# A change to a kernel

A Trainium2 kernel in raw Bass. Each change is traced through the code before it is run; then its result is given, and at the end why.

## The inputs

From the reference program:

~~~python
D_MODEL = 1024
BATCH = 1
SEQ = 256
DEPTH = 2
N_A_LAYERS = DEPTH // 2
N_B_LAYERS = DEPTH - N_A_LAYERS
LRU_WIDTH = D_MODEL
LRU_HEADS = 8
LRU_BLOCK = LRU_WIDTH // LRU_HEADS
CONV_WIDTH = 4
LRU_C = 8.0
HEAD_DIM = 64
N_HEADS = D_MODEL // HEAD_DIM
N_KV_GROUPS = 4
HEADS_PER_GROUP = N_HEADS // N_KV_GROUPS
CMP_BLOCK = 32
CMP_STRIDE = 16
CMP_HIDDEN = 256
SLC_BLOCK = 64
SLC_TOPK = 16
N_LOCAL_BLOCKS = 2
WINDOW = 512
Q_BLOCK = 128
ROPE_THETA = 10000.0
FFN_HIDDEN = ((8 * D_MODEL // 3 + 255) // 256) * 256
EPS = 1e-6
NEG = -1e30
FORCE = 1e30
HGRN_HEADS = 4
HGRN_HEAD_DIM = 128
HGRN_WIDTH = HGRN_HEADS * HGRN_HEAD_DIM
HGRN_CHUNK = 64
SB_HEADS = 8
SB_HEAD_DIM = 64
SB_WIDTH = SB_HEADS * SB_HEAD_DIM
SB_BLOCK = 128
FFN_DIM = 3584
N_EXPERTS = 8
TOP_K = 2
RMS_EPS = 1e-6
IN_WIDTH = 4 * HGRN_WIDTH + 3 * SB_WIDTH + 2 * D_MODEL
_drawn_inputs = setup_inputs
def setup_inputs(seed=0):
    out = dict(first_inputs(seed))
    for name, value in second_inputs(seed + 1).items():
        if name != "x":
            out[name + "_2"] = value
    return out
def setup_inputs(seed=0):
    import zlib
    import numpy as np
    out = dict(_drawn_inputs(seed))
    spreads = {}
    factors = {'a_norm': 3.064,
     'a_gate_b': 8.0,
     'kv_norm': 5.099,
     'k_norm': 5.017,
     'cmp_pos': 5.136,
     'cmp_b1': 6.709,
     'cmp_b2': 5.374,
     'b_norm': 6.486,
     'b_gate_b': 8.0,
     'q_norm': 6.794,
     'mix_norm_2': 5.081,
     'hgrn_lb_logits_2': 4.311,
     'hgrn_out_norm_2': 6.547,
     'ffn_norm_2': 9.887,
     'final_norm_2': 7.449}
    for name, (base, spread) in spreads.items():
        noise = np.random.default_rng([zlib.crc32(name.encode()), seed]).standard_normal(out[name].shape)
        drawn = base * np.exp(spread * noise) if base else spread * noise
        out[name] = __import__('jax').numpy.asarray(drawn.astype(out[name].dtype))
    for name, factor in factors.items():
        out[name] = (out[name] * factor).astype(out[name].dtype)
    return out
~~~

## The kernel

This version passes the check below. Parts that the changes do not touch are left out, as marked.

~~~python
from contextlib import ExitStack
import numpy as np
import concourse.bass as bass
from concourse import mybir
F32 = mybir.dt.float32
F32R = mybir.dt.float32r
I32 = mybir.dt.int32
U8 = mybir.dt.uint8
ACT = mybir.ActivationFunctionType
ALU = mybir.AluOpType
AX = mybir.AxisListType
P = 128
S = 256
M = S // P
D = 1024
KD = D // P
EPS = 1e-6
NEG = -1e30
SLOT = 4096
HD, NH, NG = 64, 16, 4
# ... lines 21 to 29 left out
FB = 512
# ... lines 31 to 33 left out
E = 8
GIVE_BANKS = [5, 6, 7, 2]
ITEMS = 12
MIN_ITEMS = 2 * S // P
NBB = F_B // FB
# ... lines 39 to 115 left out
    def take(self, eng):
        self.n += 1
        eng.wait_ge(self.filled, self.n)
        return self.banks[(self.n - 1) % len(self.banks)]
def weight_plan():
    plan, fills = {}, [0, 0, 0]
# ... lines 122 to 126 left out
        plan[key] = (s, fills[s])
# ... lines 128 to 131 left out
        plan[name] = [((nxt + kind) % 3, fills[(nxt + kind) % 3]) for kind in range(3)]
# ... lines 133 to 152 left out
    for layer in range(2):
# ... lines 154 to 164 left out
def build(nc, A, out, dbg=None):
    plan, order = weight_plan()
    ctx = ExitStack()
    with ctx:
        def sbuf(name, shape, dt=F32, stack=ctx):
            return stack.enter_context(nc.sbuf_tensor(name, shape, dt))
        def sem(name):
            return ctx.enter_context(nc.semaphore(name))
        x = sbuf("x", [P, M, D])
        xn = sbuf("xn", [P, M, D])
        with ExitStack() as st:
            uT = sbuf("uT", [P, KD, S], stack=st)
            raw = sbuf("raw", [P, 3, SLOT], stack=st)
        uh = sbuf("uh", [P, KD, S], F32R)
        raw_low = sbuf("raw_low", [P, 3, SLOT], F32R)
        const = sbuf("const", [P, CONST_F32.shape[1]])
# ... lines 181 to 186 stand in the diff
        def col(name, i=0, n=1):
            return cols[:, COL[name] + i:COL[name] + i + n]
        with ExitStack() as st:
# ... lines 190 to 198 left out
        with ExitStack() as st:
            wh = sbuf("wh", [P, 3, SLOT], F32R, stack=st)
            wl = sbuf("wl", [P, 3, SLOT], F32R, stack=st)
            with ExitStack() as inner:
                xmh = sbuf("xmh", [P, KD, P], F32R, stack=inner)
                xml = sbuf("xml", [P, KD, P], F32R, stack=inner)
                xg = sbuf("xg", [P, D], stack=inner)
# ... lines 206 to 209 left out
            hb = sbuf("hb", [P, FB], stack=st)
            hh = sbuf("hh", [P, FB], F32R, stack=st)
            hl = sbuf("hl", [P, FB], F32R, stack=st)
# ... lines 213 to 219 stand in the diff
            qn = sbuf("qn", [P, M, D], stack=st)
            tmp_a = sbuf("tmp_a", [P, D], stack=st)
            tmp_b = sbuf("tmp_b", [P, D], stack=st)
# ... lines 223 to 232 left out
            qT = sbuf("qT", [P, NH, S], stack=st)
# ... lines 234 to 269 left out
        rt = uT[:, 3:6, :].rearrange("p a b -> p (a b)")
        R_, at = {}, 0
        for name, w in [("logit", M * E), ("above", M * E * E), ("equal", M * E * E), ("rank", M * E), ("sel", 3 * E), ("pos", 3 * E),
# ... lines 273 to 279 stand in the diff
        pick, pickw = uT[:, 0:1, :].rearrange("p a (m t) -> p (a m) t", m=M), uT[:, 1:2, :].rearrange("p a (m t) -> p (a m) t", m=M)
# ... lines 281 to 288 stand in the diff
        bc_in = sem("bc_in")
        x_in = sem("x_in")
        w2_in, masks_in, wr_in, ye_in, final_in = sem("w2_in"), sem("masks_in"), sem("wr_in"), sem("ye_in"), sem("final_in")
        q_zeroed, o_filled, o_read = sem("q_zeroed"), sem("o_filled"), sem("o_read")
        kvc_out, kvc_in = sem("kvc_out"), sem("kvc_in")
        stage = sem("stage")
        dve_order, act_order = sem("dve_order"), sem("act_order")
        v_filled, v_read = sem("v_filled"), sem("v_read")
        a_filled, a_read = sem("a_filled"), sem("a_read")
        s_filled, s_read = sem("s_filled"), sem("s_read")
        norm_sq, norm_ms, norm_rt, norm_xn = sem("norm_sq"), sem("norm_ms"), sem("norm_rt"), sem("norm_xn")
# ... lines 300 to 305 left out
        first_high, first_low = sem("first_high"), sem("first_low")
# ... lines 307 to 316 left out
        sel_ready, lmax_ready, lexp_ready = sem("sel_ready"), sem("lmax_ready"), sem("lexp_ready")
        wh_full = [sem(f"wh_full{s}") for s in range(3)]
        wl_full = [sem(f"wl_full{s}") for s in range(3)]
# ... lines 320 to 329 stand in the diff
        out_ready, out_sent = sem("out_ready"), sem("out_sent")
        block = ctx.enter_context(nc.Block())
        marks = {}
        half_used = {}
        freed = {}
        class Side:
# ... lines 336 to 347 left out
            def barrier(self, name):
                self.n += 1
                marks[name] = self.n
                self.eng.drain().then_inc(stage, 1)
                self.eng.wait_ge(stage, 3 * self.n)
            def see(self, s, by=1):
                self.counts[s.name] = self.counts.get(s.name, 0) + by
                self.eng.wait_ge(s, self.counts[s.name])
            def link(self, ins, order):
                self.counts["order"] = self.counts.get("order", 0) + 1
                ins.then_inc(order, 1)
                self.eng.wait_ge(order, self.counts["order"])
# ... lines 360 to 363 left out
        def half_view(layer, q, store=raw):
# ... lines 365 to 370 left out
        MOE_B, MOE_U = 12 + NBB, 24 + 2 * NBB
# ... lines 372 to 374 left out
        def load_rows(eng, g):
            at = 0
            for name, r in ROWS[g]:
                eng.dma_start(rowbuf[at:at + r, g, :], flat_view(A[name]).rearrange("(r q) -> r q", q=P)).then_inc(rows_in[g], 16)
                at += r
        @block.tensor
        def _(pe):
# ... lines 382 to 665 left out
            def mixer(layer):
                norm(split="normalised")
                tiles = {t: ("mix_in", layer, t) for t in range(11)}
# ... lines 669 to 707 left out
                def sb_keep(h):
# ... lines 709 to 717 left out
                    mm(ps[:, b, S:S + P], ident, C("neg_not_before"), start=False, stop=True).then_inc(a_filled, 1)
# ... lines 719 to 790 left out
                for t in range(2):
                    for c in range(2):
                        half_natural(me.v, Q_OUT + 2 * t + c)
                    released(("mix_out", layer, t), me.v)
                drained(me.v)
            me.barrier("mix0")
# ... lines 797 to 803 stand in the diff
            turned = []
            for j in range(4):
                ring = (me.v, me.a)[j % 2]
# ... lines 807 to 812 left out
            pe.wait_ge(wr_in, 16)
# ... lines 814 to 823 left out
            mm(ps[:, b, 0:3 * E], C("before"), R_["sel"], start=True, stop=False)
            mm(ps[:, b, E:3 * E].rearrange("p (a e) -> p a e", e=E), C("one"), sel[:, 0:1, :].to_broadcast([P, 2, E]),
               start=False, stop=False)
            mm(ps[:, b, 2 * E:3 * E], C("one"), sel[:, 1, :], start=False, stop=True).then_inc(v_filled, 1)
# ... lines 828 to 836 stand in the diff
                    t = tr(ps[:, 5 + k // 4, (k % 4) * P:(k % 4 + 1) * P], xg[:, k * P:(k + 1) * P], ident)
                t.then_inc(picked, 1)
            def turn_weighted():
# ... lines 840 to 843 left out
            def give_back():
                pe.wait_ge(pickT_ready, 1)
                pe.wait_ge(hl_ready, MOE_U + NBB * n)
                pe.wait_ge(ye_taken, n + 1)
                pe.wait_ge(ye_half, 1)
                for m in range(M):
                    for half in range(2):
                        mm(ps[:, GIVE_BANKS[2 * m + half], :], pickT[:, m * P:(m + 1) * P],
                           ye[:, half * FB:(half + 1) * FB], start=True, stop=True).then_inc(put_done, 1)
# ... lines 853 to 859 left out
            def item(it, last=False):
                B, U = it * NBB + MOE_B, it * NBB + MOE_U
# ... lines 862 to 864 left out
                step(B + (NBB - 1), U + (NBB - 1), mid=turn_weighted if last else lambda: turn_tokens(it))
                if last:
                    turn(U + (NBB - 1), FB)
# ... lines 868 to 879 stand in the diff
            pe.wait_ge(items_ready, 1)
            n = pe.value_load(rti[0:1, 0:1], min_val=MIN_ITEMS, max_val=ITEMS)
            with pe.Fori(0, n - 1) as it:
# ... lines 883 to 885 left out
        def _(act):
# ... lines 887 to 891 left out
            def high_parts(g, off):
                for j in range(4):
                    b = me.s.take(act)
                    for kk_ in range(2):
                        k = 2 * j + kk_
                        dst = xh[:, k, :] if g != "mix_norm_2" else uh[:, k, :]
                        t = fn(dst, ps[:, b, kk_ * S:(kk_ + 1) * S], ACT.Copy, scale=col(g, off + k))
                    t.then_inc(norm_h, 1)
            def norm(g=None, ready=None):
                for m in range(M):
                    fn(xn[:, m, :], x[:, m, :], ACT.Square, accum_out=small[:, m:m + 1]).then_inc(norm_sq, 1)
                me.see(norm_ms)
                fn(small[:, 4:6], small[:, 2:4], ACT.Sqrt).then_inc(norm_rt, 1)
# ... lines 905 to 915 left out
            norm([(uT, "a_norm", 0)], ready=lambda: act.wait_ge(v_read, 1))
            me.see(lam_abs)
            fn(lam[:, 1, :], lam[:, 0, :], ACT.Exp, scale=-1.0).then_inc(lam_exp, 1)
            for f in range(KD):
# ... lines 920 to 922 left out
                act.nop().then_inc(a_read, 1)
            act.nop().then_inc(ri_ready, 1)
# ... lines 925 to 928 left out
            fn(th[:], th[:], ACT.Sqrt, scale=-1.0).then_inc(sq_ready, 1)
# ... lines 930 to 933 left out
            act.nop().then_inc(yg_ready, 1)
# ... lines 935 to 938 left out
            def high(name, kind, b, U, n):
# ... lines 940 to 942 left out
                fn(wh[:, kind, 0:n], raw[:, s, 0:n], ACT.Copy).then_inc(wh_full[kind], 1)
            def arrived_first(name, kind):
                s, f = plan[name][kind]
                act.wait_ge(slot_full[s], 16 * (f + 1))
            def silu(u, w, root=1.0):
                act.wait_ge(g_done, u + 1)
                wait(h_ready, u)
                fn(sg[:, 0:w], ps[:, 0, 0:w], ACT.Silu, scale=root).then_inc(sg_ready, 1)
            def high_h(u, w):
                act.wait_ge(t_done, u + 1)
                wait(d_done, u)
                fn(hh[:, 0:w], ps[:, 2, 0:w], ACT.Copy).then_inc(hh_ready, 1)
            def ffn(name, g, off):
# ... lines 956 to 960 left out
                fn(wh[:, 0, 0:n], raw[:, plan[name][0][0], 0:n], ACT.Copy).then_inc(first_high, 1)
                fn(wh[:, 0, n:], raw[:, plan[name][0][0], n:], ACT.Copy).then_inc(wh_full[0], 1)
                high(name, 1, 0, U0, SLOT)
                for m in range(M):
                    fn(xn[:, m, :], x[:, m, :], ACT.Square, accum_out=small[:, m:m + 1]).then_inc(norm_sq, 1)
                me.see(norm_ms)
                fn(small[:, 4:6], small[:, 2:4], ACT.Sqrt).then_inc(norm_rt, 1)
# ... lines 968 to 989 left out
            for t in range(3):
                b = me.a.take(act)
                fn(kvn[:, 1, t * 512:(t + 1) * 512], ps[:, b, :], ACT.Copy).then_inc(a_read, 1)
                if t == 0:
                    marks["kvc_a"] = me.a.n
                if t == 2:
                    act.wait_ge(a_read, me.a.n)
                    act.nop().then_inc(kvn_ready, 1)
            def root(n, rows=P):
                me.see(ms_ready)
                fn(stat[0:rows, 1, 0:n], stat[0:rows, 0, 0:n], ACT.Sqrt).then_inc(root_ready, 1)
            for _ in range(2 * M):
                root(NG)
            for t in range(2):
                b = me.a.take(act)
                fn(qn[:, 1, t * 512:(t + 1) * 512], ps[:, b, :], ACT.Copy).then_inc(a_read, 1)
            act.wait_ge(a_read, me.a.n)
            act.nop().then_inc(qn_ready, 1)
            for m in range(M):
                root(NH)
            b = me.a.take(act)
# ... lines 1011 to 1017 stand in the diff
                    c0 = NCMP + w * S + m * P
                    fn(kT[:, :, c0:c0 + P], ps[:, b, :].rearrange("p (g t) -> p g t", g=NG), ACT.Copy).then_inc(a_read, 1)
            b = me.a.take(act)
# ... lines 1021 to 1026 stand in the diff
                    for p0 in (0, HD):
                        heads = qT[p0:p0 + HD, 8 * j:8 * j + 8, m * P:(m + 1) * P].rearrange("p (c a) t -> p c a t", a=2)
                        t = fn(heads[:, :, p0 // HD, :], ps[p0:p0 + HD, b, :].rearrange("p (c t) -> p c t", c=4), ACT.Copy)
# ... lines 1030 to 1040 left out
            def turned(i, m):
                b = me.a.take(act)
                n = 2 * (m + 1) * P
                fn(pT[:, i % 2, 0:n], ps[:, b, 0:n], ACT.Copy).then_inc(a_read, 1)
                b = me.a.take(act)
                fn(pcT[0:NCMP, i % 2, :], ps[0:NCMP, b, 0:P], ACT.Copy).then_inc(a_read, 1)
# ... lines 1047 to 1054 left out
            me.barrier("ffn1")
            ffn("ffn1", "f_norm", KD)
            def mixer(layer):
                def high_half(q):
                    arrived(act, half_key(layer, q))
                    if q >= 2:
                        act.wait_ge(*half_used[layer, q - 2])
                    fn(wmh[:, q % 2], half_view(layer, q), ACT.Copy).then_inc(mh_ready, 1)
# ... lines 1063 to 1078 left out
                act.nop().then_inc(qh_ready, 1)
# ... lines 1080 to 1089 left out
                for c in range(4):
                    b = me.a.take(act)
                    fn(sqT[:, c, :], ps[:, b, 0:S], ACT.Copy, scale=HD ** -0.5).then_inc(a_read, 1)
# ... lines 1093 to 1103 left out
                for i in range(HALVES):
# ... lines 1105 to 1108 left out
                    dst, c0 = dests[j]
                    b = me.a.take(act)
                    fn(dst[:, :, c0 + c * HW:c0 + (c + 1) * HW], ps[:, b, :].rearrange("p (m n) -> p m n", m=M),
                       ACT.Copy).then_inc(a_read, 1)
# ... lines 1113 to 1125 left out
                fn(small[:, 24:32], small[:, 16:24], ACT.Sqrt).then_inc(ort_ready, 1)
                high_half(Q_OUT)
                high_half(Q_OUT + 1)
                for m in range(M):
                    b = me.a.take(act)
                    fn(oaT[:, :, m * P:(m + 1) * P], ps[:, b, :].rearrange("p (k t) -> p k t", k=4), ACT.Copy).then_inc(a_read, 1)
                for j in range(4):
                    b = me.s.take(act)
                    fn(uh[:, 2 * j:2 * j + 2, :].rearrange("p k t -> p (k t)"), ps[:, b, :], ACT.Copy).then_inc(norm_h, 1)
# ... lines 1135 to 1138 left out
            me.barrier("ffn2")
# ... lines 1140 to 1142 left out
            me.barrier("moe")
            for j in (1, 3):
                b = me.a.take(act)
                for kk_ in range(2):
# ... lines 1147 to 1167 stand in the diff
                t.then_inc(xh_ready, 1)
            def item(it, last=False):
                U = it * NBB + MOE_U
# ... lines 1171 to 1187 left out
                if last:
                    act.wait_ge(pickT_done, 1)
                    fn(pickT, ps[:, 7, 0:S], ACT.Copy).then_inc(pickT_ready, 1)
                    high_h(u, FB)
                    fn(small[:, 40:41], small[:, 2:3], ACT.Sqrt)
                    act.wait_ge(d_done, u + 1)
# ... lines 1194 to 1200 stand in the diff
            high("moe", 1, 1, MOE_U + 1, SLOT)
            act.wait_ge(items_ready, 1)
            n = act.value_load(rti[0:1, 0:1], min_val=MIN_ITEMS, max_val=ITEMS)
# ... lines 1204 to 1206 left out
            for m in range(M):
                me.see(x_final)
                fn(xn[:, 1, :], x[:, m, :], ACT.Square, accum_out=small[:, m:m + 1]).then_inc(fin_sq, 1)
                me.see(fin_ms)
                fn(small[:, 4 + m:5 + m], small[:, 2 + m:3 + m], ACT.Sqrt).then_inc(fin_rt, 1)
        @block.vector
        def _(dve):
# ... lines 1214 to 1216 left out
            def norm(g=None):
                me.norms += 1
                me.see(norm_sq, M)
                v.tensor_scalar(small[:, 2:4], small[:, 0:2], 1.0 / D, EPS, ALU.mult, ALU.add).then_inc(norm_ms, 1)
                me.see(norm_rt)
                link(v.reciprocal(small[:, 6:8], small[:, 4:6]))
                for m in range(M):
                    v.tensor_scalar(xn[:, m, :], x[:, m, :], small[:, 6 + m:7 + m], None, ALU.mult).then_inc(norm_xn, 1)
                if g is None:
                    return
                for j in (0, 2):
# ... lines 1228 to 1232 left out
                    t.then_inc(v_read, 1)
# ... lines 1234 to 1242 left out
            def residual(t, m):
                b = me.v.take(dve)
                xs = x[:, m, t * 512:(t + 1) * 512]
                v.tensor_tensor(xs, xs, ps[:, b, :], ALU.add).then_inc(v_read, 1)
            def columns(g):
                b = me.v.take(dve)
                v.tensor_copy(cols[:, g * P:g * P + ROWS_USED[g]], ps[:, b, 0:ROWS_USED[g]]).then_inc(v_read, 1)
            columns(0)
            dve.wait_ge(v_read, me.v.n)
# ... lines 1252 to 1271 left out
            for f in range(KD):
                b = me.v.take(dve)
                v.tensor_copy(zp[:, f, CONV - 1:], ps[:, b, 0:S]).then_inc(v_read, 1)
                dve.wait_ge(v_read, me.v.n)
# ... lines 1276 to 1283 left out
            v.tensor_tensor(rg[:], rg[:], lam[:, 7, :].unsqueeze(2).to_broadcast([P, KD, S]), ALU.mult).then_inc(la_ready, 1)
# ... lines 1285 to 1302 left out
            def low(name, kind, B, n):
                dve.wait_ge(wh_full[kind], B + 1)
                v.tensor_tensor(wl[:, kind, 0:n], raw[:, plan[name][kind][0], 0:n], wh[:, kind, 0:n].bitcast(F32),
                                ALU.subtract).then_inc(wl_full[kind], 1)
# ... lines 1307 to 1315 left out
            def low_h(u, w):
                dve.wait_ge(hh_ready, u + 1)
                v.tensor_tensor(hl[:, 0:w], ps[:, 2, 0:w], hh[:, 0:w].bitcast(F32), ALU.subtract).then_inc(hl_ready, 1)
# ... lines 1319 to 1324 left out
            def ffn(name, g, off):
# ... lines 1326 to 1329 left out
                v.tensor_tensor(wl[:, 0, 0:n], raw[:, plan[name][0][0], 0:n], wh[:, 0, 0:n].bitcast(F32),
                                ALU.subtract).then_inc(first_low, 1)
# ... lines 1332 to 1475 left out
            def mixer(layer):
# ... lines 1477 to 1572 left out
                def collect(j, lv):
                    if lv == 128:
                        b = me.v2.take(dve)
                        v.tensor_copy(sx[:].rearrange("p h t -> p (h t)"), ps[:, b, :]).then_inc(v_read, 1)
                        dve.wait_ge(v_read, me.v2.n)
                        return
                    mask = lmask[:, j * P:(j + 1) * P].unsqueeze(1).to_broadcast([P, 4, P])
                    for hp in range(2):
                        b = me.v2.take(dve)
                        v.copy_predicated(sd[:, 2 * hp:2 * hp + 2].rearrange("p a m t -> p (a m) t"), mask,
                                          ps[:, b, :].rearrange("p (n t) -> p n t", n=4)).then_inc(v_read, 1)
                    dve.wait_ge(v_read, me.v2.n)
                me.v2.n = me.v.n
                levels = [0] + LEVELS + [64, 128]
                def softplus(h):
# ... lines 1588 to 1593 left out
                    v.tensor_tensor(diag, diag, C("before").unsqueeze(1).to_broadcast([P, 2, P]), ALU.mult).then_inc(sp_ready, 1)
                k = 0
                low_half(8)
                for i in range(HALVES):
                    if 9 + i < Q_OUT:
                        low_half(9 + i)
                    if i in LEVEL_AT:
# ... lines 1601 to 1604 left out
                        dve.nop().then_inc(level_ready, 1)
                        k += 1
                        if k < len(levels):
                            exponents(levels[k])
                            dve.nop().then_inc(decay_ready, 1)
# ... lines 1610 to 1619 left out
                def gated_branch(dst, m, half):
                    cs = slice(half * 512, half * 512 + 512)
                    b = me.v.take(dve)
                    return v.tensor_tensor(dst[:, m, cs], ps[:, b, :], dst[:, m, cs], ALU.mult).then_inc(v_read, 1)
                me.see(gates_on)
                gated_branch(sgb, 0, 0)
                for m in range(M):
                    b = me.v.take(dve)
                    v.tensor_copy(oa[:, m, :], ps[:, b, :]).then_inc(v_read, 1)
                dve.wait_ge(v_read, me.v.n)
# ... lines 1630 to 1634 left out
                dve.nop().then_inc(oms_ready, 1)
# ... lines 1636 to 1642 left out
                v.tensor_tensor(o8, o8, small[:, 32:40].unsqueeze(2).to_broadcast([P, 8, P]), ALU.mult).then_inc(oa_ready, 1)
# ... lines 1644 to 1647 left out
                def low_sum(half):
                    for j in (2 * half, 2 * half + 1):
# ... lines 1650 to 1652 left out
                        v.tensor_tensor(two(ul), ps[:, b, :], two(uh).bitcast(F32), ALU.subtract).then_inc(s_read, 1)
                for half in range(2):
                    for m in range(M):
                        gated_branch(sga, m, half)
                        dve.wait_ge(v_read, me.v.n)
# ... lines 1658 to 1662 left out
                for q in range(4):
                    b = me.v.take(dve)
                    xs = x[:, :, q * HW:(q + 1) * HW]
                    v.tensor_tensor(xs, xs, ps[:, b, :].rearrange("p (m n) -> p m n", m=M), ALU.add).then_inc(v_read, 1)
# ... lines 1667 to 1670 left out
            me.barrier("ffn2")
# ... lines 1672 to 1674 left out
            me.barrier("moe")
            for j in (0, 2):
                b = me.v.take(dve)
                for kk_ in range(2):
# ... lines 1679 to 1687 stand in the diff
            link(v.memset(R_["sel"][:, M * E:], 0.0))
            per_m = lambda name: R_[name].rearrange("p (m e) -> p m e", m=M)
            lm = R_["logit"].rearrange("p (m e) -> p m e", m=M)
            gt8, eq8 = (R_[k].rearrange("p (m e f) -> p m e f", m=M, e=E) for k in ("above", "equal"))
# ... lines 1692 to 1696 left out
            equal = R_["equal"].rearrange("p (m n) -> p m n", m=M)
            link(v.tensor_tensor(equal, equal, C("lower_e").unsqueeze(1).to_broadcast([P, M, E * E]), ALU.mult))
            link(v.tensor_tensor(R_["above"], R_["above"], R_["equal"], ALU.add))
# ... lines 1700 to 1728 stand in the diff
            link(v.tensor_scalar(R_["more"], count, P + 0.5, None, ALU.is_gt))
            link(v.memset(R_["tiles"][:, 0:1], 1.0))
            link(v.tensor_tensor(R_["tiles"], R_["tiles"], R_["more"], ALU.add))
            link(v.tensor_tensor_scan(R_["upto"], R_["ones"], R_["tiles"], 0.0, ALU.mult, ALU.add))
            by_item = [P, ITEMS, E]
            past = R_["past"].rearrange("p (i e) -> p i e", e=E)
            v.tensor_tensor(R_["start"], R_["upto"], R_["tiles"], ALU.subtract)
            link(v.tensor_tensor(past, C("iota_i").unsqueeze(2).to_broadcast(by_item), R_["upto"].unsqueeze(1).to_broadcast(by_item),
                                 ALU.is_ge))
            link(v.tensor_reduce(R_["expert"], past, AX.X, ALU.add))
# ... lines 1739 to 1750 stand in the diff
                                 R_["start"].unsqueeze(1).to_broadcast([P, M, E]), ALU.add))
            link(v.tensor_tensor(R_["flat"], R_["flat"], R_["sel"][:, 0:M * E], ALU.mult))
            v.tensor_reduce(R_["high"], flat, AX.X, ALU.max)
            link(v.tensor_reduce(R_["both"], flat, AX.X, ALU.add))
# ... lines 1755 to 1761 stand in the diff
            v.tensor_tensor(per_m("is_high"), flat, over_e(R_["high"]), ALU.is_equal)
            link(v.tensor_reduce(R_["sum"], w, AX.X, ALU.add))
            v.tensor_scalar(R_["tail"], R_["upto"][:, E - 1:E], -float(P), float(P - 1), ALU.mult, ALU.add)
            link(v.reciprocal(R_["sum"], R_["sum"]))
            v.tensor_scalar(R_["rel"], R_["high"], R_["tail"], None, ALU.add)
            link(v.tensor_tensor(w, w, over_e(R_["sum"]), ALU.mult))
            v.tensor_scalar(R_["in_tail"], R_["rel"], -0.5, None, ALU.is_gt)
# ... lines 1769 to 1771 left out
            v.tensor_tensor(R_["step_back"], R_["rows"][:, 2:4], R_["rows"][:, 0:2], ALU.subtract)
            link(v.tensor_reduce(R_["w_low"], w, AX.X, ALU.add))
            link(v.tensor_tensor(R_["step_back"], R_["step_back"], R_["in_tail"], ALU.mult))
            v.tensor_tensor(R_["w_given"], R_["w_high"], R_["in_tail"], ALU.mult)
            link(v.tensor_tensor(R_["rows"][:, 2:4], R_["rows"][:, 2:4], R_["step_back"], ALU.subtract))
            link(v.tensor_tensor(R_["w_given"], R_["w_high"], R_["w_given"], ALU.subtract))
            def take_rows(it, halves=(0, 1)):
                dve.wait_ge(d_done, it * NBB + MOE_U + NBB)
# ... lines 1780 to 1784 left out
                    t = v.tensor_scalar(pickw[:, m, :], C("iota_slot"), R_["rel"][:, m:m + 1], R_["w_high"][:, m:m + 1],
                                        ALU.is_equal, ALU.mult)
# ... lines 1787 to 1796 left out
            def item(it, last=False):
                B, U = it * NBB + MOE_B, it * NBB + MOE_U
# ... lines 1799 to 1806 left out
                if last:
                    step(1)
                    dve.wait_ge(xg_in, n * 16)
                    v.tensor_copy(idx[:, 4:6], R_["rows"][:, 2:4]).then_inc(given_rows, 1)
# ... lines 1811 to 1815 left out
                if not last:
                    low("moe", 0, B + NBB, SLOT)
                hidden(u, FB)
                if not last:
                    low_tokens(it + 2)
# ... lines 1821 to 1828 stand in the diff
                    step(NBB, before=lambda: take_rows(it))
            low("moe", 0, MOE_B + 1, SLOT)
            hidden(MOE_U, FB)
            low("moe", 1, MOE_B + 1, SLOT)
# ... lines 1833 to 1845 left out
            for m in range(M):
                me.see(fin_sq)
                v.tensor_scalar(small[:, 2 + m:3 + m], small[:, m:m + 1], 1.0 / D, EPS, ALU.mult, ALU.add).then_inc(fin_ms, 1)
# ... lines 1849 to 1853 left out
        def _(sp_eng):
            sy = sp_eng
            sy.dma_start(x[:], A["x"].rearrange("a (m p) d -> p (a m) d", p=P)).then_inc(x_in, 16)
            sy.dma_start(const[:], A["const_f32"]).then_inc(const_in, 16)
# ... lines 1858 to 1861 left out
            def fill(s, src, k, w, free=None):
                if free or held[s]:
                    sy.wait_ge(*(free or held[s]))
                sy.dma_start(raw[:, s, 0:k * w].rearrange("p (k n) -> p k n", k=k), src).then_inc(slot_full[s], 16)
# ... lines 1866 to 1890 left out
                        ffn_tiles("ffn2", A["dense_w_gate_2"][0], A["dense_w_up_2"][0], A["dense_w_down_2"][0])
# ... lines 1892 to 1929 left out
            def one(kind, w, e, B, cs):
                src = w[bass.ds(e, 1), :, cs, :] if kind == 2 else w[bass.ds(e, 1), :, :, cs]
                sy.wait_ge(wl_full[kind], B)
# ... lines 1933 to 1940 left out
            def item(it, last=False):
                B = it * NBB + MOE_B
# ... lines 1943 to 1964 left out
        def _(po):
            load_rows(po, 1)
            for name, (at, w) in BC.items():
                po.dma_start(bc[:, at:at + w], flat_view(A[name]).partition_broadcast(P)).then_inc(bc_in, 16)
            po.wait_ge(stage, 3 * marks["nsa"])
# ... lines 1970 to 1975 stand in the diff
            po.wait_ge(kvc_out, 16)
            for kv in range(2):
                for g in range(NG):
                    r = (kv * NG + g) * NCMP
                    for half in range(2):
# ... lines 1981 to 1994 stand in the diff
                nc.gpsimd.memset(sd[:], 0.0).then_inc(pool_set, 1)
                po.wait_ge(pool_set, 3 * layer + 2)
# ... lines 1997 to 2023 stand in the diff
_INS = ["x", "a_norm", "a_w_in", "a_conv_w", "a_conv_b", "a_gate_w", "a_gate_b", "a_lambda", "a_w_out", "kv_norm",
        "kv_w", "k_norm", "cmp_pos", "cmp_w1", "cmp_b1", "cmp_w2", "cmp_b2", "b_norm", "b_w_in", "b_gate_b", "q_norm",
        "b_w_out", "f_norm", "f_w_in", "f_w_out", "mix_norm_2", "w_in_2", "hgrn_lb_logits_2", "hgrn_out_norm_2",
        "w_branch_hgrn_2", "w_branch_sb_2", "w_out_2", "ffn_norm_2", "dense_w_gate_2", "dense_w_up_2",
# ... lines 2028 to 2040 left out
~~~

## The check

Each version is built for the chip and then run in the instruction-level simulator with its race detector on. The run must end, and the outputs must be finite and agree with the reference within bounds. A version can fail by a data race, a semaphore race, a deadlock, NaN or inf, wrong values, a read of memory that it has not written, or a refusal by the build. The simulator fills memory that was never written with NaN and refuses most reads of bytes that still belong to an earlier tile.

## Change 1, to the kernel above

~~~diff
--- before.py
+++ after.py
@@ -181,6 +181,7 @@
         cols = sbuf("cols", [P, 2 * P])
         bc = sbuf("bc", [P, BC_W])
         small = sbuf("small", [P, 64])
+        wr = bc[:, 0:KD * E]
         def C(name, rows=P):
             a, w = CONSTS[name]
             return const[0:rows, a:a + w]
@@ -213,7 +214,6 @@
             ye = sbuf("ye", [P, D], stack=st)
             rti = sbuf("rti", [1, 16], I32, stack=st)
             idx = sbuf("idx", [P, 6], I32, stack=st)
-            wr = sbuf("wr", [P, KD * E], stack=st)
         with ExitStack() as st:
             ubT = sbuf("ubT", [P, KD, S], stack=st)
             kvn = sbuf("kvn", [P, M, 6 * NG * HD], stack=st)
@@ -273,7 +273,7 @@
                         ("tiles", E), ("more", E), ("ones", E), ("upto", E), ("start", E), ("past", ITEMS * E), ("expert", ITEMS),
                         ("flat", M * E), ("high", M), ("both", M), ("rows", 4), ("scaled", M * E), ("neg_max", M), ("exp", M * E),
                         ("weight", M * E), ("sum", M), ("is_high", M * E), ("w_low", M), ("w_high", M), ("tail", 1), ("rel", M),
-                        ("in_tail", M), ("w_given", M), ("step_back", M)]:
+                        ("in_tail", M), ("w_given", M), ("step_back", M), ("root_of", M)]:
             R_[name] = rt[:, at:at + w]
             at += w
         sel = R_["sel"].rearrange("p (m e) -> p m e", e=E)
@@ -281,8 +281,7 @@
         pickT = uT[:, 2, :]
         ps = ctx.enter_context(nc.psum_tensor("ps", [P, 8, 512], F32))
         kv_scratch = nc.dram_tensor("kv_scratch", [S, 512], F32, kind="Internal").ap()
-        xg_rows = nc.dram_tensor("xg_rows", [(ITEMS + 1) * P, D], F32, kind="Internal").ap()
-        ye_rows = nc.dram_tensor("ye_rows", [ITEMS * P, D], F32, kind="Internal").ap()
+        item_rows = nc.dram_tensor("item_rows", [(ITEMS + 1) * P, D], F32, kind="Internal").ap()
         slot_full = [sem(f"slot_full{s}") for s in range(3)]
         const_in = sem("const_in")
         rows_in = [sem(f"rows_in{i}") for i in range(2)]
@@ -320,10 +319,10 @@
         g_done, u_done, t_done, d_done = sem("g_done"), sem("u_done"), sem("t_done"), sem("d_done")
         sg_ready, h_ready, hh_ready, hl_ready, d_added = (
             sem("sg_ready"), sem("h_ready"), sem("hh_ready"), sem("hl_ready"), sem("d_added"))
-        pick_ready, picked, xh_ready, xl_ready = sem("pick_ready"), sem("picked"), sem("xh_ready"), sem("xl_ready")
+        pick_ready, picked, xh_ready, xl_ready, xh_first = sem("pick_ready"), sem("picked"), sem("xh_ready"), sem("xl_ready"), sem("xh_first")
         pickw_ready, pickT_done, pickT_ready, put_done = sem("pickw_ready"), sem("pickT_done"), sem("pickT_ready"), sem("put_done")
         items_ready, rows_known, rows_gone, xg_in = sem("items_ready"), sem("rows_known"), sem("rows_gone"), sem("xg_in")
-        zeroed, zero_sent = sem("zeroed"), sem("zero_sent")
+        zero_sent = sem("zero_sent")
         ye_taken, ye_half, ye_out = sem("ye_taken"), sem("ye_half"), sem("ye_out")
         given_rows, rows_back, rows_added, x_final = sem("given_rows"), sem("rows_back"), sem("rows_added"), sem("x_final")
         fin_sq, fin_ms, fin_rt = sem("fin_sq"), sem("fin_ms"), sem("fin_rt")
@@ -797,7 +796,6 @@
             mixer(0)
             me.barrier("ffn2")
             ffn("ffn2")
-            pe.wait_ge(zero_sent, 32)
             me.barrier("mix1")
             mixer(1)
             me.barrier("moe")
@@ -828,9 +826,8 @@
             def gather():
                 for k in range(KD):
                     o = ps[:, 5 + k // 4, (k % 4) * P:(k % 4 + 1) * P]
-                    mm(o, xn[:, 0, k * P:(k + 1) * P], pick[:, 0, :], start=True, stop=False)
-                    t = mm(o, xn[:, 1, k * P:(k + 1) * P], pick[:, 1, :], start=False, stop=True)
-                t.then_inc(picked, 1)
+                    mm(o, x[:, 0, k * P:(k + 1) * P], pick[:, 0, :], start=True, stop=False)
+                    mm(o, x[:, 1, k * P:(k + 1) * P], pick[:, 1, :], start=False, stop=True).then_inc(picked, 1)
             def turn_tokens(it):
                 pe.wait_ge(xg_in, 16 * it + 16)
                 for k in range(KD):
@@ -868,12 +865,12 @@
                     down(B + (NBB - 1), U + (NBB - 1), FB, begin=False)
                     give_back()
                 else:
-                    pe.wait_ge(xh_ready, it + 2)
+                    pe.wait_ge(xh_ready, it + 1)
                     pe.wait_ge(xl_ready, it + 2)
                     step(B + NBB, U + NBB, end=True)
             pe.wait_ge(pick_ready, 1)
             gather()
-            pe.wait_ge(xh_ready, 1)
+            pe.wait_ge(xh_first, KD)
             pe.wait_ge(xl_ready, 1)
             gate_up(0, MOE_B, MOE_U, 0, FB, parts=True, hi=xmh, lo=xml)
             gate_up(1, MOE_B, MOE_U, 0, FB, hi=xmh, lo=xml)
@@ -1011,7 +1008,6 @@
             fn(hidden_n, ps[0:NG * NCMP, b, :], ACT.Copy).then_inc(a_read, 1)
             me.see(gate_ready)
             fn(gate[:], gate[:], ACT.Sigmoid).then_inc(gated, 1)
-            act.wait_ge(q_zeroed, 1)
             for m in range(M):
                 for w in range(2):
                     b = me.a.take(act)
@@ -1021,6 +1017,7 @@
             for j in range(4):
                 t = fn(h1T[:, j, 0:NG * NCMP], ps[:, b, j * 64:j * 64 + NG * NCMP], ACT.Gelu_apprx_tanh, bias=col("cmp_b1", j))
             t.then_inc(a_read, 1)
+            act.wait_ge(zero_sent, 16)
             for m in range(M):
                 for j in range(2):
                     b = me.a.take(act)
@@ -1147,21 +1144,25 @@
                     k = 2 * j + kk_
                     t = fn(uT[:, k, :], ps[:, b, kk_ * S:(kk_ + 1) * S], ACT.Copy, scale=col("ffn_norm_2", KD + k))
                 t.then_inc(a_read, 1)
-            arrived_first("moe", 0)
-            nh = SLOT // 2
-            fn(wh[:, 0, 0:nh], raw[:, plan["moe"][0][0], 0:nh], ACT.Copy).then_inc(first_high, 1)
             for m in range(M):
                 fn(xg[:] if m else gb[:], x[:, m, :], ACT.Square, accum_out=small[:, m:m + 1]).then_inc(norm_sq, 1)
             me.see(norm_ms)
             fn(small[:, 4:6], small[:, 2:4], ACT.Sqrt).then_inc(norm_rt, 1)
+            arrived_first("moe", 0)
+            nh = SLOT // 2
+            fn(wh[:, 0, 0:nh], raw[:, plan["moe"][0][0], 0:nh], ACT.Copy).then_inc(first_high, 1)
             fn(wh[:, 0, nh:], raw[:, plan["moe"][0][0], nh:], ACT.Copy).then_inc(wh_full[0], 1)
+            for k in range(KD):
+                act.wait_ge(picked, k + 1)
+                fn(xmh[:, k, :], ps[:, 5 + k // 4, (k % 4) * P:(k % 4 + 1) * P], ACT.Copy,
+                   scale=col("ffn_norm_2", KD + k)).then_inc(xh_first, 1)
             high("moe", 1, 0, MOE_U, SLOT)
             me.see(lmax_ready)
             for m in range(M):
                 t = fn(R_["exp"][:, m * E:(m + 1) * E], R_["scaled"][:, m * E:(m + 1) * E], ACT.Exp, bias=R_["neg_max"][:, m:m + 1])
             t.then_inc(lexp_ready, 1)
             def take_tokens(count, u):
-                act.wait_ge(picked, count)
+                act.wait_ge(picked, count + (KD - 1))
                 act.wait_ge(u_done, u)
                 for j in range(2):
                     t = fn(xmh[:, 4 * j:4 * j + 4, :], ps[:, 5 + j, :].rearrange("p (k t) -> p k t", k=4), ACT.Copy)
@@ -1194,7 +1195,6 @@
                     fn(ye[:, FB:], ps[:, 4, :], ACT.Copy).then_inc(ye_half, 1)
                 else:
                     step(NBB)
-            take_tokens(1, MOE_U)
             high("moe", 2, 0, MOE_U, SLOT)
             silu(MOE_U, FB)
             high("moe", 0, 1, MOE_U + 1, SLOT)
@@ -1679,9 +1679,11 @@
                     k = 2 * j + kk_
                     t = v.tensor_scalar(uT[:, k, :], ps[:, b, kk_ * S:(kk_ + 1) * S], col("ffn_norm_2", KD + k), None, ALU.mult)
                 t.then_inc(v_read, 1)
-            me.see(first_high)
-            nh, g0 = SLOT // 2, plan["moe"][0][0]
-            v.tensor_tensor(wl[:, 0, 0:nh], raw[:, g0, 0:nh], wh[:, 0, 0:nh].bitcast(F32), ALU.subtract).then_inc(first_low, 1)
+            me.norms += 1
+            me.see(norm_sq, M)
+            v.tensor_scalar(small[:, 2:4], small[:, 0:2], 1.0 / D, EPS, ALU.mult, ALU.add).then_inc(norm_ms, 1)
+            me.see(norm_rt)
+            link(v.reciprocal(small[:, 6:8], small[:, 4:6]))
             b = me.v.take(dve)
             v.tensor_copy(R_["logit"], ps[:, b, 0:M * E]).then_inc(v_read, 1)
             dve.wait_ge(v_read, me.v.n)
@@ -1700,29 +1702,34 @@
             link(v.tensor_reduce(R_["rank"], R_["above"].rearrange("p (n f) -> p n f", f=E), AX.X, ALU.add))
             link(v.tensor_scalar(R_["sel"][:, 0:M * E], R_["rank"], 1.5, None, ALU.is_lt))
             dve.nop().then_inc(sel_ready, 1)
-            me.norms += 1
-            me.see(norm_sq, M)
-            v.tensor_scalar(small[:, 2:4], small[:, 0:2], 1.0 / D, EPS, ALU.mult, ALU.add).then_inc(norm_ms, 1)
-            me.see(norm_rt)
-            link(v.reciprocal(small[:, 6:8], small[:, 4:6]))
+            over_e = lambda a: a.unsqueeze(2).to_broadcast([P, M, E])
+            link(v.tensor_tensor(R_["root_of"], sel[:, 0:M, 0], small[:, 6:8], ALU.mult))
+            me.see(first_high)
+            nh, g0 = SLOT // 2, plan["moe"][0][0]
+            v.tensor_tensor(wl[:, 0, 0:nh], raw[:, g0, 0:nh], wh[:, 0, 0:nh].bitcast(F32), ALU.subtract).then_inc(first_low, 1)
+            b = me.v.take(dve)
+            v.tensor_copy(R_["pos"], ps[:, b, 0:3 * E]).then_inc(v_read, 1)
+            dve.wait_ge(v_read, me.v.n)
+            for m in range(M):
+                t = v.tensor_scalar(pick[:, m, :], C("iota_slot"), R_["pos"][:, m * E:m * E + 1], R_["root_of"][:, m:m + 1],
+                                    ALU.is_equal, ALU.mult)
+            t.then_inc(pick_ready, 1)
+            dve.wait_ge(wh_full[0], MOE_B + 1)
+            v.tensor_tensor(wl[:, 0, nh:], raw[:, g0, nh:], wh[:, 0, nh:].bitcast(F32), ALU.subtract).then_inc(wl_full[0], 1)
+            for k in range(KD):
+                dve.wait_ge(xh_first, k + 1)
+                t = v.scalar_tensor_tensor(xml[:, k, :], ps[:, 5 + k // 4, (k % 4) * P:(k % 4 + 1) * P], col("ffn_norm_2", KD + k),
+                                           xmh[:, k, :].bitcast(F32), ALU.mult, ALU.subtract)
+            t.then_inc(xl_ready, 1)
+            low("moe", 1, MOE_B, SLOT)
+            link(v.tensor_tensor(per_m("scaled"), lm, over_e(small[:, 6:8]), ALU.mult))
+            link(v.tensor_reduce(R_["neg_max"], per_m("scaled"), AX.X, ALU.max))
+            link(v.tensor_scalar(R_["neg_max"], R_["neg_max"], -1.0, None, ALU.mult))
+            dve.nop().then_inc(lmax_ready, 1)
             dve.wait_ge(ye_in, 16)
             for m in range(M):
                 t = v.scalar_tensor_tensor(xn[:, m, :], x[:, m, :], small[:, 6 + m:7 + m], ye[:], ALU.mult, ALU.mult)
             t.then_inc(ye_taken, 1)
-            b = me.v.take(dve)
-            v.tensor_copy(R_["pos"], ps[:, b, 0:3 * E]).then_inc(v_read, 1)
-            dve.wait_ge(v_read, me.v.n)
-            for m in range(M):
-                t = v.tensor_scalar(pick[:, m, :], C("iota_slot"), R_["pos"][:, m * E:m * E + 1], sel[:, m, 0:1],
-                                    ALU.is_equal, ALU.mult)
-            t.then_inc(pick_ready, 1)
-            over_e = lambda a: a.unsqueeze(2).to_broadcast([P, M, E])
-            link(v.tensor_tensor(per_m("scaled"), lm, over_e(small[:, 6:8]), ALU.mult))
-            link(v.tensor_reduce(R_["neg_max"], per_m("scaled"), AX.X, ALU.max))
-            link(v.tensor_scalar(R_["neg_max"], R_["neg_max"], -1.0, None, ALU.mult))
-            dve.nop().then_inc(lmax_ready, 1)
-            dve.wait_ge(wh_full[0], MOE_B + 1)
-            v.tensor_tensor(wl[:, 0, nh:], raw[:, g0, nh:], wh[:, 0, nh:].bitcast(F32), ALU.subtract).then_inc(wl_full[0], 1)
             count = R_["pos"][:, 2 * E:3 * E]
             v.memset(R_["ones"], 1.0)
             v.tensor_scalar(R_["tiles"], count, 0.5, None, ALU.is_gt)
@@ -1739,12 +1746,11 @@
             v.tensor_copy(rti[0:1, 0:1], R_["upto"][0:1, E - 1:E])
             v.tensor_copy(rti[0:1, 1:1 + ITEMS], R_["expert"][0:1, :]).then_inc(items_ready, 1)
             def low_tokens(count):
-                dve.wait_ge(xh_ready, count)
+                dve.wait_ge(xh_ready, count - 1)
                 for j in range(2):
                     t = v.tensor_tensor(xml[:, 4 * j:4 * j + 4, :], ps[:, 5 + j, :].rearrange("p (k t) -> p k t", k=4),
                                         xmh[:, 4 * j:4 * j + 4, :].bitcast(F32), ALU.subtract)
                 t.then_inc(xl_ready, 1)
-            low_tokens(1)
             flat = per_m("flat")
             link(v.tensor_scalar(R_["start"], R_["start"], float(P), 1.0, ALU.mult, ALU.add))
             link(v.tensor_tensor(flat, R_["pos"][:, 0:M * E].rearrange("p (m e) -> p m e", m=M),
@@ -1755,7 +1761,6 @@
             v.tensor_scalar(R_["rows"][:, 2:4], R_["high"], -1.0, None, ALU.add)
             link(v.scalar_tensor_tensor(R_["rows"][:, 0:2], R_["both"], -1.0, R_["high"], ALU.add, ALU.subtract))
             v.tensor_copy(idx[:, 0:4], R_["rows"]).then_inc(rows_known, 1)
-            low("moe", 1, MOE_B, SLOT)
             me.see(lexp_ready)
             w = per_m("weight")
             link(v.tensor_tensor(R_["weight"], R_["exp"], R_["sel"][:, 0:M * E], ALU.mult))
@@ -1821,8 +1826,8 @@
                     low("moe", 1, B + NBB, SLOT)
                 low("moe", 2, B + (NBB - 1), SLOT)
                 if last:
+                    low_h(u, FB)
                     add_rows(0)
-                    low_h(u, FB)
                     add_rows(1)
                     take_rows(it, (0,))
                 else:
@@ -1970,6 +1975,9 @@
             po.dma_start(w2[:].rearrange("p k c d -> p (k c) d"),
                          A["cmp_w2"].rearrange("k (c p) d -> p (k c) d", p=P)).then_inc(w2_in, 16)
             nc.gpsimd.memset(qT[:], 0.0).then_inc(q_zeroed, 1)
+            po.wait_ge(q_zeroed, 1)
+            zeros = qT[:, 0:D // S, :].rearrange("p h t -> p (h t)").unsqueeze(1).to_broadcast([P, ITEMS + 1, D])
+            po.dma_start(item_rows.rearrange("(i p) d -> p i d", p=P), zeros).then_inc(zero_sent, 16)
             po.wait_ge(v_read, marks["kvc_v"])
             po.wait_ge(a_read, marks["kvc_a"])
             po.dma_start(kv_scratch.rearrange("(m p) n -> p m n", p=P), kvn[:, :, 0:512]).then_inc(kvc_out, 16)
@@ -1981,14 +1989,10 @@
                         src = kv_scratch[half * CS:half * CS + NCMP * CS, kv * 256 + g * HD:kv * 256 + g * HD + HD]
                         po.dma_start(xc[r:r + NCMP, half * CS * HD:(half + 1) * CS * HD].rearrange(
                             "c (l d) -> c l d", d=HD), src.rearrange("(c l) d -> c l d", l=CS)).then_inc(kvc_in, 16)
+            po.wait_ge(stage, 3 * marks["ffn1"])
+            po.dma_start(wr.rearrange("p (k e) -> p k e", e=E),
+                         A["moe_router_2"][0].rearrange("(k p) e -> p k e", p=P)).then_inc(wr_in, 16)
             for layer in range(2):
-                if layer:
-                    po.wait_ge(stage, 3 * marks["ffn2"])
-                    nc.gpsimd.memset(ye[:], 0.0).then_inc(zeroed, 1)
-                    po.wait_ge(zeroed, 1)
-                    for rows, tiles in ((xg_rows, ITEMS + 1), (ye_rows, ITEMS)):
-                        po.dma_start(rows.rearrange("(i p) d -> p i d", p=P),
-                                     ye[:].unsqueeze(1).to_broadcast([P, tiles, D])).then_inc(zero_sent, 16)
                 po.wait_ge(stage, 3 * marks[f"mix{layer}"])
                 po.dma_start(t3[:].rearrange("p h t -> p (h t)"), A["const_masks"]).then_inc(masks_in, 16)
                 nc.gpsimd.memset(keep[:], 1.0).then_inc(pool_set, 1)
@@ -1997,27 +2001,25 @@
                 nc.gpsimd.memset(keep[:].rearrange("p h (c s) -> p (h c) s", s=HC)[:, :, 0:1], 0.0).then_inc(pool_set, 1)
             po.wait_ge(stage, 3 * marks["moe"])
             po.dma_start(ye[:], A["ffn_norm_2"][1, :].partition_broadcast(P)).then_inc(ye_in, 16)
-            po.dma_start(wr[:].rearrange("p (k e) -> p k e", e=E),
-                         A["moe_router_2"][0].rearrange("(k p) e -> p k e", p=P)).then_inc(wr_in, 16)
             po.wait_ge(rows_known, 1)
             for c in range(4):
-                po.indirect_dma_start(xg_rows, bass.IndirectOffsetOnAxis(ap=idx[:, c:c + 1], axis=0), xn[:, c % 2, :], None,
+                po.indirect_dma_start(item_rows, bass.IndirectOffsetOnAxis(ap=idx[:, c:c + 1], axis=0), xn[:, c % 2, :], None,
                                       bounds_check=ITEMS * P - 1, oob_is_err=False).then_inc(rows_gone, 16)
             po.wait_ge(items_ready, 1)
             n = po.value_load(rti[0:1, 0:1], min_val=MIN_ITEMS, max_val=ITEMS)
             po.wait_ge(rows_gone, 64)
             def rows_of(t, it):
                 return t[bass.ds(it * P, P), :]
-            po.dma_start(xg[:], xg_rows[P:2 * P, :]).then_inc(xg_in, 16)
+            po.dma_start(xg[:], item_rows[P:2 * P, :]).then_inc(xg_in, 16)
             with po.Fori(1, n) as it:
                 po.wait_ge(ye_taken, it + 1)
-                po.dma_start(rows_of(ye_rows, it - 1), ye[:]).then_inc(ye_out, 16)
+                po.dma_start(rows_of(item_rows, it - 1), ye[:]).then_inc(ye_out, 16)
                 po.wait_ge(ye_out, it * 16)
-                po.wait_ge(picked, it + 1)
-                po.dma_start(xg[:], rows_of(xg_rows, it + 1)).then_inc(xg_in, 16)
+                po.wait_ge(picked, it + KD)
+                po.dma_start(xg[:], rows_of(item_rows, it + 1)).then_inc(xg_in, 16)
             po.wait_ge(given_rows, 1)
             for c, dst in ((0, gb[:]), (1, xn[:, 0, :]), (4, xg[:]), (5, xn[:, 1, :])):
-                po.indirect_dma_start(dst, None, ye_rows, bass.IndirectOffsetOnAxis(ap=idx[:, c:c + 1], axis=0),
+                po.indirect_dma_start(dst, None, item_rows, bass.IndirectOffsetOnAxis(ap=idx[:, c:c + 1], axis=0),
                                       bounds_check=ITEMS * P - 1, oob_is_err=False).then_inc(rows_back, 16)
             po.wait_ge(rows_added, 2)
             po.dma_start(xn[:, 0, :], A["final_norm_2"].partition_broadcast(P)).then_inc(final_in, 16)
~~~

### Trace

1. Hunks in order.
 - `wr` becomes `bc[:, 0:KD * E]`; its own tile goes.
 - `root_of` (2 columns) joins `R_`.
 - `xg_rows` and `ye_rows` become one `item_rows`, 13*128 rows.
 - `xh_first` is added and `zeroed` removed; PE drops its `zero_sent` wait.
 - `gather` multiplies `x` instead of `xn` and increments `picked` once per k, banks 5 and 6.
 - PE waits `xh_first` KD, later `xh_ready` it+1.
 - ACT swaps `q_zeroed` for a later `zero_sent` wait; squares move earlier; eight per-k copies into `xmh` replace `take_tokens(1, MOE_U)`.
 - DVE moves the norm first, adds `root_of` and eight per-k `xml` subtractions, and moves the `xn` scaling and `low("moe", 1, ...)`.
 - `low_h` now precedes `add_rows(0)`.
 - Pool zeroes `item_rows` from `qT`, loads `wr` after the ffn1 barrier, and waits `picked` it+KD.

2. Who still reads `bc[:, 0:64]` once `wr` lands? Pool waits `stage` at `3 * marks["ffn1"]`, so reads in the first two layers are over. The order of `BC` and any mixer read are left out. `ffn_norm_2` goes through `cols` and `ye`, `final_norm_2` through `xn`. No printed line reads `bc` later. PE waits `wr_in` 16 before the logits. Nothing printed convicts this.

3. Does `R_` still fit? Widths through `pos`: 16+128+128+16+24+24 = 336. Through `expert`: +148 = 484. Through `exp`: +58 = 542. Through `step_back`: +47 = 589; with `root_of` 591. `rt` has 3*256 = 768. Fits.

4. Zero source. `qT[:, 0:4, :]` gives 1024 floats, repeated 13 times. Pool waits `q_zeroed` 1 before the DMA. ACT waits `zero_sent` 16 before the `heads` writes. Its `kT` copies no longer wait, but they target `kT`. Pool issues this DMA before its `kvc_v` waits, so ACT cannot be stuck. Later barriers carry the completion to the scatters. Closed.

5. Can the merged DRAM rows collide? Scatters finish at `rows_gone` 64. The initial load reads tile 1. Trip it=1 writes tile 0, then reads tile 2 after `picked` 9. Trip 2 writes tile 1, whose load completed before `turn_tokens(0)` raised `picked` to 9. Trip n-1 writes n-2 and reads n, at most tile 12, the thirteenth, zeroed. The read-back uses low rows, or high rows outside the tail; `step_back` sends tail rows to the low row. The low choice has a smaller expert, hence an earlier tile, already written. Closed.

6. Counts. `gather` raises `picked` to 8; `turn_tokens(0)` to 9. `take_tokens(2, ...)` waits 2+7 = 9. Its increment makes `xh_ready` 1, which PE awaits as it+1 at it=0 and DVE as `count - 1`. `xl_ready` becomes 1 at the last per-k subtraction and 2 at `low_tokens(2)`. Middle trip it=3: `picked` 12, `take_tokens(5)` waits 12. The last item makes no further token copy. Closed.

7. Is there a cycle? ACT squares, DVE raises `norm_ms`, ACT roots, then makes `first_high`. DVE copies logits, raises `sel_ready`, sees `first_high`, takes `pos`, raises `pick_ready`. PE gathers, ACT raises `xh_first`, DVE raises `xl_ready`. DVE then does `low("moe", 1)`, which ACT's `high("moe", 1, ...)` feeds, and afterwards `lmax_ready`. No cycle. With `low_h` first in the last item, its `hh_ready` comes from ACT's `high_h`, which asks nothing of `add_rows`.

8. Arithmetic. `pick` holds 1/rms for the slot's token, so the product is normalised x. ACT scales by `ffn_norm_2`; DVE forms ps*col minus `xmh`. Later items use `xn`, which already contains root and norm weight. Consistent. `root_of` reads `small[:, 6:8]` and `sel` after `link` waits.

9. What keeps engines apart in banks 5 and 6? The PE line is `mm(ps[:, 5 + k // 4...], ..., start=False, stop=True).then_inc(picked, 1)` inside the k loop. At k=0 it finishes columns 0:128 of bank 5 and `picked` is 1. PE goes straight on to k=1, columns 128:256 of bank 5, with no wait. ACT runs `act.wait_ge(picked, k + 1)` and at k=0 reads bank 5, columns 0:128. Byte ranges differ, but bank and all four quadrants are the same. The Trainium skill's PSUM page states that a TensorE write and a ScalarE read on one bank and quadrant collide even at disjoint columns. Is there any other ordering? ACT's previous work is the second-half `wh` copy, whose end no semaphore ties to the end of `gather`; lateness would be timing only.

10. The second pair: ACT copies k=0 and raises `xh_first` 1. DVE waits `xh_first` k+1 and reads bank 5, columns 0:128, while ACT, needing only `picked` 2, reads columns 128:256 of bank 5. The same page counts read against read as a collision. At k=3 DVE is on bank 5 while ACT moves to bank 6, apart; for k=4..6 the overlap recurs in bank 6. The replaced code incremented `picked` after all eight groups and `xh_ready` after both banks, so neither overlap existed. `high_parts` likewise increments `norm_h` only after a whole bank.

11. `has_written`: each k group closes before the next `start=True` clears the bank, so sums are intact.

12. Weighing. Counts, DRAM reuse, zeroing and space all close. The unseen `BC` layout leaves a small doubt. The fault that follows from printed lines is the unordered use of banks 5 and 6 by PE, ACT and DVE in the per-k pipeline; the ACT/DVE overlap is likely on most schedules. The forecast is a PSUM bank conflict; the remaining doubt is whether the detector judges by bank or by bytes.

Verdict before the run: it fails with a data race (chance of passing: 42 in 100).

### Result

The version failed with a data race.

~~~text
PsumBankConflict: PSUM bank conflict (core 0): Activation READ(ps) and the earlier PE WRITE(ps) both use PSUM bank 5, partitions 0-31, and nothing orders them: the earlier instruction is PE instruction #6725 and engine Activation is only synchronized with PE instructions through #6719.
Prior Instruction I-6240 :  PE Matmult out=[dt.float32@ps_set+2944:[[4096, 128], [1, 128]]] in=[dt.float32@uT_set+128:[[2048, 128], [1, 128]], dt.float32@x_set+1408:[[2048, 128], [1, 128]]] start_tensor_calc=False stop_tensor_calc=True tile_size=(128, 128) tile_position=(0, 0)  update:S[picked]++1
Current Instruction I-8437 : ACT Activation wait:S[picked]>=1 out=[dt.float32r@xmh_set:[[1024, 128], [1, 128]]] in=[dt.float32@ps_set+2560:[[4096, 128], [1, 128]], 0, dt.float32@cols_set+152:[[256, 128], [1, 1]], 0] func=ActivationFunctionType.Copy  update:S[xh_first]++1
~~~

## Trying a fix

Step 9 names this fault: Activation I-8437 reads bank 5 on `picked` >= 1 while PE I-6240 writes its next columns. Step 10's ACT/DVE overlap is the same slip. Both waits need whole-bank counts, 4 and 8, which retain the two-bank pipeline.

~~~diff
--- before.py
+++ after.py
@@ -1154,5 +1154,5 @@
             fn(wh[:, 0, nh:], raw[:, plan["moe"][0][0], nh:], ACT.Copy).then_inc(wh_full[0], 1)
             for k in range(KD):
-                act.wait_ge(picked, k + 1)
+                act.wait_ge(picked, 4 * (k // 4 + 1))
                 fn(xmh[:, k, :], ps[:, 5 + k // 4, (k % 4) * P:(k % 4 + 1) * P], ACT.Copy,
                    scale=col("ffn_norm_2", KD + k)).then_inc(xh_first, 1)
@@ -1718,5 +1718,5 @@
             v.tensor_tensor(wl[:, 0, nh:], raw[:, g0, nh:], wh[:, 0, nh:].bitcast(F32), ALU.subtract).then_inc(wl_full[0], 1)
             for k in range(KD):
-                dve.wait_ge(xh_first, k + 1)
+                dve.wait_ge(xh_first, 4 * (k // 4 + 1))
                 t = v.scalar_tensor_tensor(xml[:, k, :], ps[:, 5 + k // 4, (k % 4) * P:(k % 4 + 1) * P], col("ffn_norm_2", KD + k),
                                            xmh[:, k, :].bitcast(F32), ALU.mult, ALU.subtract)
~~~

ACT enters bank 5 after PE's fourth group and bank 6 after the eighth; DVE follows ACT by the same whole-bank counts. The totals of `picked`, `xh_first` and `xl_ready` stay as they were, and `gather` waits for neither reader, so no cycle appears. The remaining risk is a fault later in the expert loop, in the merged `item_rows` or in the values of the shared `bc`, which the first stop may have hidden. Chance of passing: 83 in 100.

The patched version passed the check.

The patched version passes the check; it was not run on a chip. The two waits order PE, ACT and DVE bank by bank, which cures the fault. Given up is the per-k overlap inside a bank; PE on bank 6 with ACT on bank 5 stays possible, as does ACT on bank 6 with DVE on bank 5. "Writes its next columns" is wrong for I-6240: `ps_set+2944` is columns 384:512, the k=3 group. The DVE wait was not tested alone, so its need is not proven by a run.

## Why change 1 failed

The rule is the Trainium skill's, on the PSUM page: engines are kept apart by bank and quadrant, not by address. A TensorE write overlapping a ScalarE read collides even at disjoint columns, raising an error and mostly corrupting the read. Before the change `picked` rose once, after both banks, and `xh_ready` after both copies. A chip is exposed too; the failing version was not run there.

The trace in hindsight. Step 9 decided it, and it holds. The result settles the doubt in step 12, "whether the detector judges by bank or by bytes": it judges by bank, with columns 0:128 read against 384:512 written. Step 10's second fault, ACT and DVE together in one bank, was not reported, since the PE conflict stopped the run. It follows from the code and the skill page, and the patched version closes it through the wait on `xh_first`. Step 2 rested on the unprinted `BC` layout, and it says too much of its barrier: `me.barrier("ffn1")` stands before `ffn("ffn1", ...)`, so the wait at `3 * marks["ffn1"]` ends only the reads before that call, not all reads in the first two layers. Step 6's `take_tokens` calls inside `item`, and the tail of step 7, rested on left-out lines (the `xh_ready` increment is printed); the patched version keeps those parts and their counts, and passes.

To carry over. When a change moves a semaphore increment from once per group of banks to once per slice, check whether the producer's next slice, or the next reader's, lies in the same PSUM bank and quadrants. Disjoint columns do not separate engines.
